# Differential and stick-breaking attention, PEER expert layers and a recurrent block

A Trainium2 kernel in Tile, and a series of changes to it. Each change is traced through the code, then its result is given.

`Stream` loads weight tiles by DMA from the Sync queue into three `raw` buffers; Scalar and Vector split each into a rounded part `hi` and a remainder `lo`, and three matmuls per product recover the precision. `layer0` and `layer1` project on TensorE while `Background` advances generator-based attention heads one step per `tick()`. `peer` writes its hidden rows to DRAM in `H` and the routing weights to `G`, then a second stage multiplies the two row by row and accumulates the value rows in four PSUM banks. `block2` joins attention with a linear recurrence and ends in an MLP. Slots of each pool tag and tracked tile dependencies order the engines, and the body runs under `tc.manual_schedule()`.

## The inputs

The reference program's inputs, by name, type and shape:

~~~text
x: float32 [1, 256, 1024]
ln_g: float32 [2, 2, 1024]
ln_b: float32 [2, 2, 1024]
w_qkv_a: float32 [1, 1024, 3072]
w_o_a: float32 [1, 1024, 1024]
lambda_qk_a: float32 [1, 4, 64]
subln_g_a: float32 [1, 128]
w_kv_b: float32 [1024, 2048]
w_q_b: float32 [1, 1024, 1024]
w_o_b: float32 [1, 1024, 1024]
peer_w_q: float32 [2, 1024, 1024]
peer_sub_keys: float32 [2, 8, 2, 128, 64]
peer_u: float32 [2, 16384, 1024]
peer_v: float32 [2, 16384, 1024]
attn_pre_norm_2: float32 [1, 1024]
attn_post_norm_2: float32 [1, 1024]
w_in_2: float32 [1, 1024, 7168]
conv_w_2: float32 [1, 4, 1024]
conv_b_2: float32 [1, 1024]
w_rg_a_2: float32 [1, 4, 256, 256]
b_rg_a_2: float32 [1, 1024]
w_rg_i_2: float32 [1, 4, 256, 256]
b_rg_i_2: float32 [1, 1024]
lru_lambda_2: float32 [1, 1024]
w_branch_attn_2: float32 [1, 1024, 1024]
w_branch_lru_2: float32 [1, 1024, 1024]
w_out_2: float32 [1, 1024, 1024]
mlp_pre_norm_2: float32 [1, 1024]
mlp_post_norm_2: float32 [1, 1024]
w_mlp_up_2: float32 [1, 1024, 4096]
w_mlp_down_2: float32 [1, 4096, 1024]
~~~

## The kernel

This version passes the check below. Parts that the changes do not touch are left out, as marked.

~~~python
import math
from contextlib import ExitStack
import numpy as np
import concourse.bass as bass
import concourse.tile as tile
from concourse import mybir
F32 = mybir.dt.float32
F32R = mybir.dt.float32r
F16 = mybir.dt.float16
U16 = mybir.dt.uint16
I32 = mybir.dt.int32
AF = mybir.ActivationFunctionType
ALU = mybir.AluOpType
AX = mybir.AxisListType
P = 128
D = 1024
T = 256
NB = 2
KD = D // P
ALPHA = (2.0 * 2) ** 0.25
NEG = -1e30
LOWEST = -3.4028234663852886e38
GSCALE = 2.0 ** 14
PQ_EVERY = 6
PARTS = 3
DEFER = 6
ROUTE_US = 1.45
GSPLIT = 112
class Stream:
    def __init__(self, nc, raw, parts, srcs, ahead, split_ahead):
        self.nc, self.raw, self.parts, self.srcs = nc, raw, parts, srcs
        self.ahead, self.split_ahead = ahead, split_ahead
        self.loaded, self.cut, self.used = [], [], 0
        self.own = {}
    def load(self, upto):
        while len(self.loaded) < min(upto, len(self.srcs)):
            i = len(self.loaded)
            t = self.raw.tile([P, 1024], F32, tag="raw", name=f"raw{i}")
            self.nc.sync.dma_start(t, self.srcs[i])
            self.loaded.append(t)
    def split(self, upto, oldest):
        while len(self.cut) < min(upto, len(self.srcs)):
            i = len(self.cut)
            if i in self.own:
                pool, n = self.own[i], f"d{i}"
            else:
                if sum(j not in self.own for j in range(oldest, i + 1)) > PARTS:
                    return
                pool, n = self.parts, ""
            self.load(i + 1)
            raw = self.loaded[i]
            hi = pool.tile([P, 1024], F32R, tag="hi" + n, name=f"hi{i}")
            lo = pool.tile([P, 1024], F32R, tag="lo" + n, name=f"lo{i}")
            self.nc.scalar.copy(hi, raw)
            self.nc.vector.tensor_sub(lo, raw, hi)
            self.loaded[i] = None
            self.cut.append((hi, lo))
    def next(self, held=0):
        i = self.used
        self.used += 1
        self.load(i + 1 + self.ahead)
        self.split(i + 1 + self.split_ahead, i - held)
        got = self.cut[i]
        self.cut[i] = None
        return got
    def keep(self, first, count, pool):
        for i in range(self.used + first, self.used + first + count):
            assert i >= len(self.cut)
            self.own[i] = pool
class Background:
    def __init__(self):
        self.live, self.owed, self.taken = [], {}, 0
    def add(self, gen):
        self.live.append(gen)
    def two_banks(self):
        while self.taken == 2:
            yield
        self.taken += 1
    def tick(self, budget=0.0):
        self.taken = 0
        for g in list(self.live):
            spent = self.owed.pop(g, 0.0)
            while spent < budget or budget == 0.0:
                try:
                    cost = next(g)
                except StopIteration:
                    self.live.remove(g)
                    break
                if cost is None or budget == 0.0:
                    spent = budget
                    break
                spent += cost
            if g in self.live:
                self.owed[g] = spent - budget
    def drain(self):
        while self.live:
            self.tick()
class Kernel:
    def __init__(self, tc, ctx, a):
        self.tc, self.ctx, self.a = tc, ctx, a
        self.nc = tc.nc
        self.bg = Background()
        self.const = ctx.enter_context(tc.tile_pool(name="const", bufs=1))
        self.psp = ctx.enter_context(tc.tile_pool(name="psp", bufs=1, space=bass.MemoryType.PSUM))
        self.dram = ctx.enter_context(tc.tile_pool(name="dram", bufs=1, space=bass.MemoryType.DRAM))
        raw = ctx.enter_context(tc.tile_pool(name="raw", bufs=3))
        parts = ctx.enter_context(tc.tile_pool(name="parts", bufs=PARTS))
        self.st = Stream(self.nc, raw, parts, self.plan(), 2, 2)
        self.n = 0
        c = self.const
        self.xh = c.tile([P, KD, T], F32R, tag="xh", name="xh")
        self.xl = c.tile([P, KD, T], F32R, tag="xl", name="xl")
        self.ident = c.tile([P, P], F32, tag="ident", name="ident")
        self.nc.sync.dma_start(self.ident, a["c_ident"])
    def ps(self, tag):
        self.n += 1
        return self.psp.tile([P, 512], F32, tag=tag, name=f"ps_{tag}{self.n}", bufs={"acc": 4, "h": 2, "m": 2}[tag])
    def mm3(self, out, lh, ll, rh, rl, start, stop):
        mm = self.nc.tensor.matmul
        mm(out, lh, rh, start=start, stop=False)
        mm(out, lh, rl, start=False, stop=False)
        mm(out, ll, rh, start=False, stop=stop)
    def part(self, hi, lo, src):
        self.nc.scalar.copy(hi, src)
        self.nc.vector.tensor_sub(lo, src, hi)
    def proj_t(self, xh, xl):
        hi, lo = self.st.next()
        hi = hi.rearrange("p (k n) -> p k n", k=KD)
        lo = lo.rearrange("p (k n) -> p k n", k=KD)
        o = self.ps("h")[:, :T]
        for k in range(KD):
            self.mm3(o, hi[:, k], lo[:, k], xh[:, k], xl[:, k], k == 0, k == KD - 1)
        return o
    def mm_n(self, acc, xh, xl, hi, lo, start, stop):
        mm = self.nc.tensor.matmul
        for x, w, a, b in ((xh, hi, start, False), (xh, lo, False, False), (xl, hi, False, stop)):
            for half in range(2):
                mm(acc[half], x, w[:, half * 512 : half * 512 + 512], start=a, stop=b)
    def proj_n(self, xh, xl, count, pool, ready=None):
        defer = min(DEFER, count - 2)
        self.st.keep(count - defer, defer, pool)
# ... lines 142 to 158 left out
        return acc
    def proj_half(self, xh, xl, dst):
        acc = [self.ps("h") for _ in range(NB)]
        mm = self.nc.tensor.matmul
        for j in range(4):
            hi, lo = self.st.next()
            for k in range(2):
                kk = 2 * j + k
                w = slice(k * 512, k * 512 + 512)
                for b in range(NB):
                    t = slice(b * P, b * P + P)
                    self.mm3(acc[b], xh[:, kk, t], xl[:, kk, t], hi[:, w], lo[:, w], kk == 0, kk == KD - 1)
            if j < 3:
                self.bg.tick()
        for b in range(NB):
            self.nc.scalar.copy(dst[:, b], acc[b])
        self.bg.tick()
    def rsqrt(self, pool, out, v, eps, scale=1.0):
        nc = self.nc
        x, y, z = (pool.tile([P, 1], F32, tag=f"rs_{c}", name=f"rs{c}{self.n}") for c in "xyz")
# ... lines 179 to 186 left out
    def bcast(self, pool, src, tag):
        t = pool.tile([P, D], F32, tag=tag, name=f"{tag}{self.n}")
        self.n += 1
        self.nc.sync.dma_start(t, src.unsqueeze(0).to_broadcast([P, D]))
        return t
    def gains(self, pool, tag, *srcs):
        t = pool.tile([P, len(srcs), D], F32, tag=tag, name=f"gains{self.n}")
        self.n += 1
        for i, src in enumerate(srcs):
            self.nc.sync.dma_start(t[:, i], src.unsqueeze(0).to_broadcast([P, D]))
        return [t[:, i] for i in range(len(srcs))]
    def transposed(self, b, src):
        for h in range(2):
            ps = self.ps("m")
# ... lines 201 to 206 left out
    def ln_stats(self, pool, b, acc, x):
        nc = self.nc
        y = pool.tile([P, D], F32, tag="ln_y", name=f"lny{self.n}", bufs=2)
        st = pool.tile([P, 2, 6], F32, tag="ln_s", name=f"lns{self.n}", bufs=2)
        mv = pool.tile([P, 2], F32, tag="ln_m", name=f"lnm{self.n}", bufs=2)
        r = pool.tile([P, 1], F32, tag="ln_r", name=f"lnr{self.n}", bufs=2)
# ... lines 213 to 220 left out
    def ln_apply(self, out, y, mean, r, g, beta):
        for h in range(2):
            s = slice(h * 512, h * 512 + 512)
            self.nc.vector.scalar_tensor_tensor(y[:, s], y[:, s], mean, g[:, s], ALU.subtract, ALU.mult)
            self.nc.vector.scalar_tensor_tensor(out[:, s], y[:, s], r, beta[:, s], ALU.mult, ALU.add)
    def layer_norm(self, pool, acc, x, g, beta, after=None):
        self.ln_apply(x[:, 0], *self.ln_stats(pool, 0, acc[0], x), g, beta)
        u0 = after(0) if after else x[:, 0]
        s1 = self.ln_stats(pool, 1, acc[1], x)
        self.transposed(0, u0)
        self.ln_apply(x[:, 1], *s1, g, beta)
        self.transposed(1, after(1) if after else x[:, 1])
# ... lines 233 to 252 left out
    def plan_peer(self, layer):
        a, out, n = self.a, [], 0
        for i in range(P):
            if i % PQ_EVERY == 0 and n < 8:
                out.append(a["peer_w_q"][layer * 8 + n])
                n += 1
            out.append(a["peer_u"][layer, i])
        return out + [a["peer_v"][layer, i] for i in range(P)]
    def layer0(self, pool_x):
        nc, tc, a = self.nc, self.tc, self.a
        with ExitStack() as ctx:
            one = ctx.enter_context(tc.tile_pool(name="l0", bufs=1))
            two = ctx.enter_context(tc.tile_pool(name="l0b", bufs=2))
            nc.scalar.preload_act_table_set("natural_log_exp_and_others")
            xt = one.tile([P, KD, T], F32, tag="xt", name="xt0")
            for i in range(4):
                nc.scalar.dma_start(xt[:, 2 * i : 2 * i + 2], a["xT"][:, 2 * i : 2 * i + 2])
                if i == 0:
                    self.st.load(1)
                self.part(self.xh[:, 2 * i : 2 * i + 2], self.xl[:, 2 * i : 2 * i + 2], xt[:, 2 * i : 2 * i + 2])
            self.st.split(2, 0)
            cos = one.tile([P, T], F32, tag="cos", name="cos0")
            sin = one.tile([P, T], F32, tag="sin", name="sin0")
            nc.sync.dma_start(cos, a["c_cos"])
            nc.sync.dma_start(sin, a["c_sin"])
            ones = one.tile([P, P], F32, tag="ones", name="ones0")
            nc.gpsimd.memset(ones, 1.0 / P)
            eps = one.tile([P, 1], F32, tag="eps", name="eps0")
            nc.gpsimd.memset(eps, 1e-5)
            lp = one.tile([P, 4, 64], F32, tag="lp", name="lp0")
            nc.sync.dma_start(lp.rearrange("p a b -> p (a b)"), a["lam"].unsqueeze(0).to_broadcast([P, 256]))
            gcol = one.tile([P, 1], F32, tag="gcol", name="gcol0")
            nc.sync.dma_start(gcol, a["subln"])
            nc.vector.tensor_scalar(gcol, gcol, 0.8, None, ALU.mult)
            lprod = one.tile([P, 2, 64], F32, tag="lprod", name="lprod0")
            ls = one.tile([P, 2], F32, tag="ls", name="ls0")
            lam = one.tile([P, 1], F32, tag="lamc", name="lam0")
            nc.vector.tensor_tensor(lprod, lp[:, 0:4:2], lp[:, 1:4:2], ALU.mult)
            nc.vector.tensor_reduce(ls, lprod, AX.X, ALU.add)
            nc.scalar.activation(ls, ls, AF.Exp)
            nc.vector.tensor_tensor(lam, ls[:, 0:1], ls[:, 1:2], ALU.subtract)
            nc.vector.tensor_scalar(lam, lam, 0.8 - 0.6 * math.exp(0.0), None, ALU.add)
            x = pool_x.tile([P, NB, D], F32, tag="x", name="x0")
            oh = one.tile([P, KD, T], F32R, tag="oh", name="oh0")
            ol = one.tile([P, KD, T], F32R, tag="ol", name="ol0")
            v = one.tile([P, NB, D], F32, tag="v", name="v0")
            halves, past, done = set(), set(), set()
            def rope(ab):
                mc = two.tile([P, 2, T], F32, tag="mc", name=f"mc{self.n}")
                ms = two.tile([P, 2, T], F32, tag="ms", name=f"ms{self.n}")
                r = two.tile([P, 2, T], F32, tag="rr", name=f"rr{self.n}", bufs=4)
                self.n += 1
                nc.gpsimd.tensor_tensor(mc, ab, cos.unsqueeze(1).to_broadcast([P, 2, T]), ALU.mult)
                nc.vector.tensor_tensor(ms, ab, sin.unsqueeze(1).to_broadcast([P, 2, T]), ALU.mult)
                yield
                nc.vector.tensor_tensor(r[:, 0], mc[:, 0], ms[:, 1], ALU.subtract)
                nc.vector.tensor_tensor(r[:, 1], mc[:, 1], ms[:, 0], ALU.add)
                yield r
            def scores(q, k):
                s = [self.ps("acc") for _ in range(4)]
                for qb in range(NB):
                    for ab in range(2):
                        for m in range(4):
                            rows = slice(32 * m, 32 * m + 32)
                            nc.tensor.matmul(
                                s[m][:, P * qb : P * qb + P * (qb + 1)],
                                q[rows, ab, qb * P : qb * P + P],
                                k[rows, ab, : P * (qb + 1)],
                                start=ab == 0,
                                stop=ab == 1,
                                tile_position=(32 * m, 0),
                            )
                return s
            def head(h, s):
                blocks = (slice(0, P), slice(P, 3 * P))
                p = two.tile([P, 2, 3 * P], F32, tag="p", name=f"p{h}", bufs=3)
                aa = two.tile([P, 3, P], F32, tag="aa", name=f"aa{h}", bufs=3)
                mx = two.tile([P, 2, 2], F32, tag="mx", name=f"mx{h}", bufs=4)
                sm = two.tile([P, 2, 2], F32, tag="sm", name=f"sm{h}", bufs=4)
                for m in range(2):
                    late = s[m][:64, 64:448].rearrange("p (a b) -> p a b", b=64)[:, 0:5:4]
                    nc.vector.memset(late, NEG)
                    for qb in range(NB):
                        nc.vector.tensor_reduce(mx[:, qb, m : m + 1], s[m][:, blocks[qb]], AX.X, ALU.max)
                nc.vector.tensor_scalar(mx, mx, -0.125, None, ALU.mult)
# ... lines 338 to 362 left out
                ast = two.tile([P, 3 * P], F32, tag="ast", name=f"ast{h}", bufs=6)
                nc.scalar.copy(ast, at[:, : 3 * P])
                yield
                while h // 4 not in halves:
                    yield
                yield from self.bg.two_banks()
                o = self.ps("m")[:, :T]
                dv = slice(h * P, h * P + P)
                nc.tensor.matmul(o, v[:, 0, dv], ast[:, :T], start=True, stop=False)
                nc.tensor.matmul(o[:, P:T], v[:, 1, dv], ast[:, T:], start=False, stop=True)
                yield
                sq = two.tile([P, T], F32, tag="sq", name=f"sq{h}")
                of = two.tile([P, T], F32, tag="of", name=f"of{h}")
                nc.scalar.activation(sq, o, AF.Square)
                nc.scalar.copy(of, o)
                yield
                yield from self.bg.two_banks()
                ms = self.ps("m")[:, :T]
                nc.tensor.matmul(ms, ones, sq, start=True, stop=True)
                yield
                rs = two.tile([P, T], F32, tag="rs", name=f"rs{h}")
                nc.scalar.activation(rs, ms, AF.Ln, bias=eps)
                nc.scalar.activation(rs, rs, AF.Exp, scale=-0.5)
                nc.vector.scalar_tensor_tensor(of, of, gcol, rs, ALU.mult, ALU.mult)
                yield
                self.part(oh[:, h], ol[:, h], of)
                done.add(h)
            def group(g, qab, kab):
                parts = [rope(qab), rope(kab)]
                for r in parts:
                    next(r)
                yield
                q, k = (next(r) for r in parts)
                yield
                s = scores(q, k)
                self.bg.add(head(2 * g, s[:2]))
                self.bg.add(head(2 * g + 1, s[2:]))
            def qk_group(g):
                qab = two.tile([P, 2, T], F32, tag="qab", name=f"qab{g}")
                kab = two.tile([P, 2, T], F32, tag="kab", name=f"kab{g}")
                for i in range(4):
                    o = self.proj_t(self.xh, self.xl)
                    nc.scalar.copy((qab, kab)[i // 2][:, i % 2], o)
                    self.bg.tick()
                self.bg.add(group(g, qab, kab))
            self.proj_half(self.xh, self.xl, v[:, :, :512])
            halves.add(0)
            nc.sync.dma_start(x, a["x"].rearrange("(b p) d -> p b d", p=P))
            for g in range(4):
                qk_group(g)
            self.proj_half(self.xh, self.xl, v[:, :, 512:])
            halves.add(1)
            gb, bb = self.gains(one, "xt", a["ln_g"][0, 0], a["ln_b"][0, 0])
            acc = self.proj_n(oh, ol, KD, one, lambda k: k in done and len(past) == 8)
            self.layer_norm(two, acc, x, gb, bb)
            return x
    def layer1(self, spill):
        nc, tc, a = self.nc, self.tc, self.a
        mm = nc.tensor.matmul
        with ExitStack() as ctx:
            one = ctx.enter_context(tc.tile_pool(name="l1", bufs=1))
            two = ctx.enter_context(tc.tile_pool(name="l1b", bufs=2))
            nc.scalar.preload_act_table_set("natural_log_exp_and_others")
            W = 3 * P
            mask = one.tile([P, W], F32, tag="mask", name="mask1")
            nc.sync.dma_start(mask, a["c_mask1"])
            tri = one.tile([P, 2, P], F32, tag="tri", name="tri1")
            nc.sync.dma_start(tri, a["c_tri"])
            v = one.tile([P, NB, D], F32, tag="v", name="v1")
            oh = one.tile([P, KD, T], F32R, tag="oh", name="oh1")
            ol = one.tile([P, KD, T], F32R, tag="ol", name="ol1")
            x = one.tile([P, NB, D], F32, tag="x", name="x1")
            halves, past, done = set(), set(), set()
            def head(c, hh, z):
                n = f"1{c}{hh}"
                f32 = lambda t: two.tile([P, W], F32, tag=t, name=t + n)
                zm = two.tile([P, W], F32, tag="zm", name="zm" + n, bufs=4)
                nc.vector.tensor_tensor(zm, z[:, :W], mask, ALU.add)
                e = f32("e")
                nc.scalar.activation(e, zm, AF.Abs)
                nc.scalar.activation(e, e, AF.Exp, scale=-1.0)
                nc.scalar.activation(e, e, AF.Ln, bias=1.0)
                yield
                sp = f32("sp")
                nc.vector.scalar_tensor_tensor(sp, zm, 0.0, e, ALU.max, ALU.add)
                yield
                r = self.ps("acc")
                mm(r[:, :W], tri[:, 0], sp, start=True, stop=False)
                mm(r[:, P : 2 * P], tri[:, 1], sp[:, 2 * P :], start=False, stop=True)
                yield
                w = two.tile([P, W], F32, tag="w", name="w" + n, bufs=10)
                nc.vector.tensor_tensor(w, zm, r[:, :W], ALU.subtract)
                nc.scalar.activation(w, w, AF.Exp)
                past.add((c, hh))
                yield
                while c // 4 not in halves:
                    yield
                yield from self.bg.two_banks()
                o = self.ps("m")[:, :T]
                dv = slice(c * P, c * P + P)
                mm(o, v[:, 0, dv], w[:, :T], start=True, stop=False)
                mm(o[:, P:T], v[:, 1, dv], w[:, T:], start=False, stop=True)
                yield
                rows = slice(64 * hh, 64 * hh + 64)
                self.part(oh[rows, c], ol[rows, c], o[rows])
                done.add((c, hh))
            def chunk(c, k, q):
                zs = [self.ps("acc") for _ in range(2)]
                for hh in range(2):
                    r = slice(64 * hh, 64 * hh + 64)
                    mm(zs[hh][:, :T], k[r, :P], q[r], start=True, stop=True, tile_position=(64 * hh, 0))
                for hh in range(2):
                    r = slice(64 * hh, 64 * hh + 64)
                    mm(zs[hh][:, T:W], k[r, P:], q[r, P:], start=True, stop=True, tile_position=(64 * hh, 0))
                for hh in range(2):
                    self.bg.add(head(c, hh, zs[hh]))
# ... lines 479 to 481 left out
            for c in range(KD):
                k, q = (two.tile([P, T], F32, tag=t, name=f"{t}1{c}") for t in "kq")
# ... lines 484 to 491 left out
            bb = self.bcast(one, a["ln_b"][1, 0], "lnb")
            acc = self.proj_n(oh, ol, KD, one, lambda c: {(c, 0), (c, 1)} <= done and len(past) == 16)
            self.layer_norm(two, acc, x, gb, bb)
            nc.sync.dma_start(spill, x)
    def peer(self, layer, spill, begin):
        nc, tc, a = self.nc, self.tc, self.a
        mm = nc.tensor.matmul
        H = self.dram.tile([P, P, T], F32, tag="H", name=f"H{layer}", bufs=1)
        gctx = ExitStack()
        lctx = ExitStack()
        parts = ((gctx, GSPLIT, P), (lctx, 0, GSPLIT))
        G = []
        for c, first, end in parts:
            gp = c.enter_context(tc.tile_pool(name=f"g{layer}{first}", bufs=1, side="right"))
            G.append((gp.tile([P, end - first, T], F32, tag="G", name=f"G{layer}{first}"), first, end))
        with ExitStack() as ctx:
            one = ctx.enter_context(tc.tile_pool(name=f"u1{layer}", bufs=1))
            two = ctx.enter_context(tc.tile_pool(name=f"u2{layer}", bufs=2))
            iota4 = one.tile([P, P, 4], F16, tag="iota4", name=f"iota4{layer}")
            iotak = one.tile([P, 16, 8], F16, tag="iotak", name=f"iotak{layer}")
            nc.sync.dma_start(iota4, a["c_iota4"])
            nc.sync.dma_start(iotak, a["c_iotak"])
            IX = [one.tile([P, 2, 16, 8], U16, tag=f"ix{b}", name=f"ix{layer}{b}") for b in range(NB)]
            PO = [one.tile([P, 16, 8], U16, tag=f"po{b}", name=f"po{layer}{b}") for b in range(NB)]
            GS = [one.tile([P, 16, 8], F32, tag=f"gs{b}", name=f"gs{layer}{b}") for b in range(NB)]
            IDT = [one.tile([P, T], F16, tag=f"idt{c}", name=f"idt{layer}{c}") for c in range(2)]
            GH = one.tile([P, T], F16, tag="gh", name=f"gh{layer}")
            GL = one.tile([P, T], F16, tag="gl", name=f"gl{layer}")
            ready = {}
            def top16(vals, idx, src, w):
                nc.vector.max(vals[:, :8], src)
                nc.vector.max_index(idx[0], vals[:, :8], src)
                nc.vector.match_replace(w, vals[:, :8], src, LOWEST)
                nc.vector.max(vals[:, 8:], w)
                nc.vector.max_index(idx[1], vals[:, 8:], w)
            def routing():
                for h in range(8):
# ... lines 529 to 538 left out
                    for b in range(NB):
                        vt = one.tile([P, 2, 16], F32, tag="vt", name=f"vt{layer}{h}{b}")
                        scr = one.tile([P, 512], F32, tag="scr", name=f"scr{layer}{h}{b}")
# ... lines 542 to 551 left out
                        gs = one.tile([P, 16], F32, tag="gs16", name=f"gs16{layer}{h}{b}")
# ... lines 553 to 560 left out
                for b in range(NB):
                    gm = one.tile([P, 1, 8], F32, tag="gm", name=f"gm{layer}{b}")
# ... lines 563 to 568 left out
                for b in range(NB):
                    sm = one.tile([P, 8], F32, tag="gsum", name=f"gsum{layer}{b}")
# ... lines 571 to 574 left out
                    for c in range(2):
                        pu = one.tile([P, 16, 8], U16, tag="pu", name=f"pu{layer}{b}{c}")
                        pf = one.tile([P, 16, 8], F16, tag="pf", name=f"pf{layer}{b}{c}")
                        xf = one.tile([P, 16, 8], F16, tag="xf", name=f"xf{layer}{b}{c}")
# ... lines 579 to 584 left out
                        idf = one.tile([P, 16, 8], F32, tag=f"idf{c}", name=f"idf{layer}{b}{c}")
                        yield 0.5
                        for k in (0, 8):
                            e = one.tile([P, 8, 16, 8], F16, tag="scr", name=f"e{layer}{b}{c}{k}")
# ... lines 589 to 612 left out
                    gsc = one.tile([P, P], F32, tag="gsc", name=f"gsc{layer}{b}")
# ... lines 614 to 618 left out
                for q in range(T // 4 + 2):
                    if q < T // 4:
                        t = slice(4 * q, 4 * q + 4)
                        oh1 = one.tile([P, P, 4], F16, tag="oh1", name=f"oh1{layer}{q}")
                        oh[q] = two.tile([P, 3, P, 4], F16, tag="oh3", name=f"oh3{layer}{q}", bufs=3)
# ... lines 624 to 628 left out
                    if q >= 2:
                        g, o = q - 2, oh.pop(q - 2)
                        ps = self.ps("acc")
                        for j in range(4):
                            out = ps[:, j * P : j * P + P]
                            mm(out, o[:, 0, :, j], o[:, 1, :, j], start=True, stop=False)
                            mm(out, o[:, 0, :, j], o[:, 2, :, j], start=False, stop=True)
                        for gt, first, end in G:
                            nc.scalar.activation(
                                gt[:, :, 4 * g : 4 * g + 4],
                                ps.rearrange("p (t i) -> p i t", t=4)[:, first:end],
                                AF.Copy,
                                scale=1.0 / GSCALE,
                            )
# ... lines 643 to 645 left out
            def store(i):
                if i in hs:
                    nc.sync.dma_start(H[:, 2 * i : 2 * i + 2], hs.pop(i))
            n = 0
            for i in range(P):
                if i % PQ_EVERY == 0 and n < 8:
                    o = self.proj_t(self.xh, self.xl)
                    qt = two.tile([P, T], F32, tag="qt", name=f"qt{layer}{n}")
                    sk = two.tile([P, P], F32, tag="sk", name=f"sk{layer}{n}")
# ... lines 655 to 658 left out
                    self.bg.tick(ROUTE_US)
                o = self.proj_t(self.xh, self.xl)
                if i % 2 == 0:
                    hs[i // 2] = two.tile([P, 2, T], F32, tag="hs", name=f"hs{layer}{i}")
# ... lines 663 to 668 left out
        with ExitStack() as ctx:
            two = ctx.enter_context(tc.tile_pool(name=f"v2{layer}", bufs=4, reuse_waits="tile"))
            hl, wl = [], []
            last = P - DEFER
            lp = None
            def weigh():
                i = len(wl)
                while len(hl) < min(i // 2 + 3, P // 2):
                    hl.append(two.tile([P, 2, T], F32, tag="hl", name=f"hl{layer}{len(hl)}"))
                    nc.sync.dma_start(hl[-1], H[:, 2 * len(hl) - 2 : 2 * len(hl)])
                w = two.tile([P, T], F32, tag="wf", name=f"wf{layer}{i}", bufs=2)
                pool, n = (two, "") if i < last else (lp, str(i))
                wh, wo = (pool.tile([P, T], F32R, tag=t + n, name=f"{t}{layer}{i}") for t in ("wh", "wo"))
                g, first, _ = G[0 if i >= GSPLIT else 1]
                nc.vector.tensor_tensor(w, g[:, i - first], hl[i // 2][:, i % 2], ALU.mult)
                wl.append((wh, wo))
                return wh, wo, w
            for i in range(2):
                self.part(*weigh())
            acc = [[self.ps("acc") for _ in range(2)] for _ in range(NB)]
            held = []
            for i in range(P):
                if i == GSPLIT:
                    lctx.close()
                    lp = lctx.enter_context(tc.tile_pool(name=f"ln{layer}", bufs=1, side="right", reuse_waits="tile"))
                    self.st.keep(last - i, DEFER, lp)
                    xr = lp.tile([P, NB, D], F32, tag="xr", name=f"xr{layer}")
                    nc.sync.dma_start(xr, spill)
                    gb, bb = self.gains(lp, "gains", a["ln_g"][layer, 1], a["ln_b"][layer, 1])
                    extra = begin(lp)
                more = weigh() if i + 2 < P else None
                hi, lo = self.st.next()
                if more:
                    self.part(*more)
                wh, wo = wl[i]
                for b in range(NB):
                    t = slice(b * P, b * P + P)
                    job = (acc[b], wh[:, t], wo[:, t], hi, lo, i == 0, i == P - 1)
                    if b == 0 or i < last:
                        self.mm_n(*job)
                    else:
                        held.append(job)
            for job in held:
                self.mm_n(*job)
            self.layer_norm(lp, acc, xr, gb, bb, extra(xr) if extra else None)
            nc.sync.dma_start(spill, xr)
            lctx.close()
            gctx.close()
    def mean_square(self, pool, out, halves, eps, tag):
        nc = self.nc
        junk = pool.tile([P, 512], F32, tag="ms_j", name=f"msj{tag}", bufs=2)
        ss = pool.tile([P, 2], F32, tag="ms_s", name=f"mss{tag}", bufs=2)
        for h in range(2):
            nc.scalar.activation(junk, halves[h], AF.Square, accum_out=ss[:, h : h + 1])
        nc.vector.tensor_tensor(ss[:, 0:1], ss[:, 0:1], ss[:, 1:2], ALU.add)
        self.rsqrt(pool, out, ss[:, 0:1], eps, 1.0 / D)
    def pre_norm(self, pool, b, x, gain, tag):
        r = pool.tile([P, 1], F32, tag="pn_r", name=f"pnr{tag}{b}", bufs=2)
        u = pool.tile([P, D], F32, tag="pn_u", name=f"pnu{tag}{b}", bufs=2)
# ... lines 728 to 732 left out
    def post_norm(self, pool, b, acc, x, gain, tag):
        r = pool.tile([P, 1], F32, tag="qn_r", name=f"qnr{tag}{b}", bufs=2)
        u = pool.tile([P, D], F32, tag="qn_u", name=f"qnu{tag}{b}", bufs=2)
# ... lines 736 to 740 left out
    def softplus_neg(self, pool, out, lam):
        nc = self.nc
        e, y, y2, acc = (pool.tile([P, KD], F32, tag=f"sp_{c}", name=f"sp_{c}") for c in ("e", "y", "y2", "a"))
# ... lines 744 to 756 left out
    def block2(self, spill):
# ... lines 758 to 760 left out
        keep = outer.enter_context(tc.tile_pool(name="b2o", bufs=1))
        with ExitStack() as ctx:
            one = ctx.enter_context(tc.tile_pool(name="b2", bufs=1))
            two = ctx.enter_context(tc.tile_pool(name="b2b", bufs=2))
            W = 3 * P
            mask = one.tile([P, W], F32, tag="mask", name="mask2")
            nc.sync.dma_start(mask, a["c_mask2"])
            cos = one.tile([P, NB, 16], F32, tag="cos", name="cos2")
            sin = one.tile([P, NB, 16], F32, tag="sin", name="sin2")
            nc.sync.dma_start(cos, a["c_cos2"])
            nc.sync.dma_start(sin, a["c_sin2"])
            cv = one.tile([P, KD, 8], F32, tag="cv", name="cv2")
            nc.sync.dma_start(cv, a["cols2"])
            nc.scalar.preload_act_table(AF.Exp)
            decay = one.tile([P, KD], F32, tag="decay", name="decay2")
            lam = one.tile([P, KD], F32, tag="lam", name="lam2")
# ... lines 777 to 779 left out
            qk = [one.tile([P, NB, D], F32, tag=t, name=t) for t in ("qn", "kn")]
            v = keep.tile([P, NB, D], F32, tag="vh", name="v2")
            ah = one.tile([P, KD, T], F32R, tag="ah", name="ah2")
            al = one.tile([P, KD, T], F32R, tag="al", name="al2")
            def rope(t, half):
                for b in range(NB):
                    z = t[:, b, half * 512 : half * 512 + 512].rearrange("p (h d) -> p h d", h=4)
                    x1, x2 = z[:, :, :16], z[:, :, 16:32]
                    c, s = (y[:, b : b + 1].to_broadcast([P, 4, 16]) for y in (cos, sin))
                    m = [one.tile([P, 4, 16], F32, tag=f"rm{j}", name=f"rm{j}{self.n}{b}") for j in range(4)]
                    for o, (i, j) in zip(m, ((x1, c), (x2, s), (x2, c), (x1, s))):
                        nc.vector.tensor_tensor(o, i, j, ALU.mult)
                    nc.vector.tensor_tensor(x1, m[0], m[1], ALU.subtract)
                    nc.vector.tensor_tensor(x2, m[2], m[3], ALU.add)
                self.n += 1
            blocks = (slice(0, P), slice(P, W))
            finished = set()
            def head(h):
                n = f"2{h}"
                d = slice(h * P, h * P + P)
                yield from self.bg.two_banks()
                pt = self.ps("m")
                for i in range(2):
                    for b in range(NB):
                        c = (2 * i + b) * P
                        nc.tensor.transpose(pt[:, c : c + P], qk[i][:, b, d], self.ident)
                yield
                th = two.tile([P, 2, T], F32, tag="th", name="th" + n)
                nc.scalar.copy(th.rearrange("p a b -> p (a b)"), pt)
                yield
                s = self.ps("acc")
                for qb in range(NB):
                    q, k = slice(qb * P, qb * P + P), slice(0, (qb + 1) * P)
                    mm(s[:, blocks[qb]], th[:, 0, q], th[:, 1, k], start=True, stop=True)
                yield
                sm = two.tile([P, W], F32, tag="sm", name="sm" + n)
                p = two.tile([P, W], F32, tag="p", name="p" + n)
                mx = two.tile([P, 2], F32, tag="mx", name="mx" + n)
                su = two.tile([P, 2], F32, tag="su", name="su" + n)
                nc.vector.tensor_tensor(sm, s[:, :W], mask, ALU.add)
                scale = P ** -0.5
                for qb in range(NB):
                    nc.vector.tensor_reduce(mx[:, qb : qb + 1], sm[:, blocks[qb]], AX.X, ALU.max)
                nc.vector.tensor_scalar(mx, mx, -scale, None, ALU.mult)
                for qb in range(NB):
                    nc.scalar.activation(
                        p[:, blocks[qb]], sm[:, blocks[qb]], AF.Exp, bias=mx[:, qb : qb + 1], scale=scale, accum_out=su[:, qb : qb + 1]
                    )
                yield
                nc.vector.reciprocal(su, su)
                for qb in range(NB):
                    nc.vector.tensor_scalar(p[:, blocks[qb]], p[:, blocks[qb]], su[:, qb : qb + 1], None, ALU.mult)
                yield
                yield from self.bg.two_banks()
                at = self.ps("m")
                for i in range(3):
                    c = slice(i * P, i * P + P)
                    nc.tensor.transpose(at[:, c], p[:, c], self.ident)
                yield
                pt = two.tile([P, W], F32, tag="pt", name="pt" + n, bufs=9)
                nc.scalar.copy(pt, at[:, :W])
                yield
                while not loaded:
                    yield
                yield from self.bg.two_banks()
                o = self.ps("m")[:, :T]
                mm(o, v[:, 0, d], pt[:, :T], start=True, stop=False)
                mm(o[:, P:T], v[:, 1, d], pt[:, T:], start=False, stop=True)
                yield
                self.part(ah[:, h], al[:, h], o)
                finished.add(h)
            def heads(first):
                for h in range(first, first + 4):
                    self.bg.add(head(h))
                    yield
                    yield
# ... lines 856 to 864 left out
            xc = one.tile([P, KD, T], F32, tag="xc", name="xc2")
            rr = one.tile([P, KD, T], F32, tag="rr", name="rr2")
            ii = one.tile([P, KD, T], F32, tag="ii", name="ii2")
            gg = one.tile([P, KD, T], F32, tag="gg", name="gg2")
            ga = one.tile([P, KD, T], F32, tag="ga", name="ga2")
            gl = one.tile([P, KD, T], F32, tag="gl", name="gl2")
            ya = one.tile([P, KD, T], F32, tag="ya", name="ya2")
            for half in range(2):
                ch = one.tile([P, 4, T], F32R, tag="ch", name=f"ch{half}")
                cl = one.tile([P, 4, T], F32R, tag="cl", name=f"cl{half}")
                for j in range(4):
                    c = half * 4 + j
                    o = self.proj_t(self.xh, self.xl)
                    xp = two.tile([P, T + 3], F32, tag="xp", name=f"xp{c}")
# ... lines 879 to 904 left out
            def lru():
# ... lines 906 to 913 left out
                aa = [two.tile([P, T], F32, tag="aa", name=f"aa{c}", bufs=KD) for c in range(KD)]
                for c in range(KD):
# ... lines 916 to 918 left out
                    m = two.tile([P, T], F32, tag="m2", name=f"m2{c}")
# ... lines 920 to 935 left out
            lh = one.tile([P, KD, T], F32R, tag="qn", name="lh2")
            ll = one.tile([P, KD, T], F32R, tag="kn", name="ll2")
# ... lines 938 to 949 left out
            mh = keep.tile([P, KD, T], F32R, tag="vh", name="mh2")
            ml = keep.tile([P, KD, T], F32R, tag="vl", name="ml2")
# ... lines 952 to 956 left out
        with tc.tile_pool(name="b2n", bufs=1, reuse_waits="tile") as two:
            x = two.tile([P, NB, D], F32, tag="x", name="x2")
# ... lines 959 to 968 left out
        with ExitStack() as ctx:
            one = ctx.enter_context(tc.tile_pool(name="mlp", bufs=1))
            two = ctx.enter_context(tc.tile_pool(name="mlpb", bufs=2))
            F = 32
            uh = one.tile([P, F, T], F32R, tag="uh", name="uh2")
            ul = one.tile([P, F, T], F32R, tag="ul", name="ul2")
            x = one.tile([P, NB, D], F32, tag="x", name="x3")
            nc.sync.dma_start(x, spill)
            gain = self.bcast(one, a["mlp_post_norm_2"][0], "gain")
            for c in range(F):
                r = two.tile([P, T], F32, tag="r", name=f"r{c}")
# ... lines 980 to 986 left out
def body(tc, a, stop="all"):
    nc = tc.nc
    with ExitStack() as ctx:
        ctx.enter_context(tc.manual_schedule())
        k = Kernel(tc, ctx, a)
        with tc.tile_pool(name="xa", bufs=1) as px:
# ... lines 993 to 996 left out
            spill = k.dram.tile([P, NB, D], F32, tag="xs", name="xs")
# ... lines 998 to 1006 left out
        def begin(pool):
            (pre,) = k.gains(pool, "pre", a["attn_pre_norm_2"][0])
            return lambda x: lambda b: k.pre_norm(pool, b, x[:, b], pre, "b")
# ... lines 1010 to 1014 left out
def layout(i):
# ... lines 1016 to 1018 left out
    r["x"] = x
    r["xT"] = np.ascontiguousarray(x.T.reshape(KD, P, T).transpose(1, 0, 2))
    def cols(w):
        return np.ascontiguousarray(w.reshape(KD, P, -1, P).transpose(2, 1, 0, 3)).reshape(-1, P, KD * P)
    def rows(w):
        return np.ascontiguousarray(w.reshape(-1, P, D))
    def halves(w):
        return np.ascontiguousarray(w.reshape(4, 2, P, 2, 512).transpose(3, 0, 2, 1, 4)).reshape(8, P, D)
    w = i["w_qkv_a"][0]
    order = []
    for g in range(4):
        for base in (0, D):
            for half in range(2):
                order += [base + (4 * g + m) * 64 + half * 32 + d for m in range(4) for d in range(32)]
    r["w_qk0"] = cols(w[:, np.array(order)])
    r["w_v0"] = halves(w[:, 2 * D :])
    r["w_o0"] = rows(i["w_o_a"][0])
    r["lam"] = i["lambda_qk_a"][0].reshape(-1)
    r["subln"] = i["subln_g_a"][0].reshape(P, 1)
    r["ln_g"], r["ln_b"] = i["ln_g"], i["ln_b"]
    pos = np.arange(T, dtype=f)
    inv = (f(10000.0) ** (-np.arange(0, 64, 2, dtype=f) / f(64))).astype(f)
    ang = (pos[:, None] * inv[None, :]).astype(f)
    r["c_cos"] = np.ascontiguousarray(np.tile(np.cos(ang).T, (4, 1))).astype(f)
    r["c_sin"] = np.ascontiguousarray(np.tile(np.sin(ang).T, (4, 1))).astype(f)
    r["c_ident"] = np.eye(P, dtype=f)
    r["c_iota4"] = np.tile(np.repeat(np.arange(P), 4).reshape(1, P, 4), (P, 1, 1)).astype(np.float16)
    r["c_iotak"] = np.tile(np.repeat(np.arange(16), 8).reshape(1, 16, 8), (P, 1, 1)).astype(np.float16)
    w = i["w_kv_b"]
    r["w_k1"] = cols(w[:, :D])
    r["w_v1"] = halves(w[:, D:])
    r["w_q1"] = cols(i["w_q_b"][0])
    r["w_o1"] = rows(i["w_o_b"][0])
    k, q = np.arange(P)[:, None], np.arange(P)[None, :]
    strict = np.where(k < q, 0.0, NEG).astype(f)
    r["c_mask1"] = np.concatenate([strict, np.zeros((P, P), f), strict], 1)
    r["c_tri"] = np.stack([(k >= q).astype(f), np.ones((P, P), f)], 1)
# ... lines 1056 to 1079 left out
def kernel(**inputs):
# ... lines 1081 to 1084 left out
    a = {k: nc.dram_tensor(k, v.shape, mybir.dt.from_np(v.dtype), kind="ExternalInput").ap() for k, v in arrays.items()}
    a["out"] = nc.dram_tensor("out", (T, D), F32, kind="ExternalOutput").ap()
# ... lines 1087 to 1091 left out
~~~

## The check

Each version is built for the chip and then run in the instruction-level simulator with its race detector on. The run must end, and the outputs must be finite and agree with the reference within bounds. A version can fail by a data race (a PSUM bank conflict among them), a semaphore race, a deadlock, NaN or inf, wrong values, a read of memory that it has not written, or a refusal by the build. The simulator fills memory that was never written with NaN and refuses most reads of bytes that still belong to an earlier tile. Tile gives a tile its slot at its first write; tiles of one tag take their slots in the order in which the code first writes them, while other ready work may be reordered; a deadlock over slots is found when the kernel is built.

## Change 1, to the kernel above

~~~diff
--- before.py
+++ after.py
@@ -25,7 +25,6 @@
 PARTS = 3
 DEFER = 6
 ROUTE_US = 1.45
-GSPLIT = 112
 class Stream:
     def __init__(self, nc, raw, parts, srcs, ahead, split_ahead):
         self.nc, self.raw, self.parts, self.srcs = nc, raw, parts, srcs
@@ -498,12 +497,8 @@
         mm = nc.tensor.matmul
         H = self.dram.tile([P, P, T], F32, tag="H", name=f"H{layer}", bufs=1)
         gctx = ExitStack()
-        lctx = ExitStack()
-        parts = ((gctx, GSPLIT, P), (lctx, 0, GSPLIT))
-        G = []
-        for c, first, end in parts:
-            gp = c.enter_context(tc.tile_pool(name=f"g{layer}{first}", bufs=1, side="right"))
-            G.append((gp.tile([P, end - first, T], F32, tag="G", name=f"G{layer}{first}"), first, end))
+        gp = gctx.enter_context(tc.tile_pool(name=f"g{layer}", bufs=1, side="right"))
+        G = gp.tile([P, P, T], F32, tag="G", name=f"G{layer}")
         with ExitStack() as ctx:
             one = ctx.enter_context(tc.tile_pool(name=f"u1{layer}", bufs=1))
             two = ctx.enter_context(tc.tile_pool(name=f"u2{layer}", bufs=2))
@@ -633,13 +628,9 @@
                             out = ps[:, j * P : j * P + P]
                             mm(out, o[:, 0, :, j], o[:, 1, :, j], start=True, stop=False)
                             mm(out, o[:, 0, :, j], o[:, 2, :, j], start=False, stop=True)
-                        for gt, first, end in G:
-                            nc.scalar.activation(
-                                gt[:, :, 4 * g : 4 * g + 4],
-                                ps.rearrange("p (t i) -> p i t", t=4)[:, first:end],
-                                AF.Copy,
-                                scale=1.0 / GSCALE,
-                            )
+                        nc.scalar.activation(
+                            G[:, :, 4 * g : 4 * g + 4], ps.rearrange("p (t i) -> p i t", t=4), AF.Copy, scale=1.0 / GSCALE
+                        )
                     yield 1.34
             self.bg.add(routing())
             hs = {}
@@ -667,39 +658,39 @@
             store(P // 2 - 1)
             self.bg.drain()
         with ExitStack() as ctx:
-            two = ctx.enter_context(tc.tile_pool(name=f"v2{layer}", bufs=4, reuse_waits="tile"))
+            two = ctx.enter_context(tc.tile_pool(name=f"v2{layer}", bufs=3, reuse_waits="tile"))
             hl, wl = [], []
-            last = P - DEFER
-            lp = None
             def weigh():
                 i = len(wl)
                 while len(hl) < min(i // 2 + 3, P // 2):
                     hl.append(two.tile([P, 2, T], F32, tag="hl", name=f"hl{layer}{len(hl)}"))
                     nc.sync.dma_start(hl[-1], H[:, 2 * len(hl) - 2 : 2 * len(hl)])
                 w = two.tile([P, T], F32, tag="wf", name=f"wf{layer}{i}", bufs=2)
-                pool, n = (two, "") if i < last else (lp, str(i))
-                wh, wo = (pool.tile([P, T], F32R, tag=t + n, name=f"{t}{layer}{i}") for t in ("wh", "wo"))
-                g, first, _ = G[0 if i >= GSPLIT else 1]
-                nc.vector.tensor_tensor(w, g[:, i - first], hl[i // 2][:, i % 2], ALU.mult)
+                wh, wo = (two.tile([P, T], F32R, tag=t, name=f"{t}{layer}{i}", bufs=DEFER + 3) for t in ("wh", "wo"))
+                nc.vector.tensor_tensor(w, G[:, i], hl[i // 2][:, i % 2], ALU.mult)
                 wl.append((wh, wo))
                 return wh, wo, w
             for i in range(2):
                 self.part(*weigh())
             acc = [[self.ps("acc") for _ in range(2)] for _ in range(NB)]
+            last = P - DEFER
             held = []
             for i in range(P):
-                if i == GSPLIT:
-                    lctx.close()
-                    lp = lctx.enter_context(tc.tile_pool(name=f"ln{layer}", bufs=1, side="right", reuse_waits="tile"))
-                    self.st.keep(last - i, DEFER, lp)
+                more = []
+                while len(wl) < min(P, i + 3 + min(i // 16, DEFER)):
+                    more.append(weigh())
+                if i == last - 2:
+                    assert len(wl) == P
+                    gctx.close()
+                    lp = gctx.enter_context(tc.tile_pool(name=f"ln{layer}", bufs=1, side="right", reuse_waits="tile"))
+                    self.st.keep(2, DEFER, lp)
                     xr = lp.tile([P, NB, D], F32, tag="xr", name=f"xr{layer}")
                     nc.sync.dma_start(xr, spill)
                     gb, bb = self.gains(lp, "gains", a["ln_g"][layer, 1], a["ln_b"][layer, 1])
                     extra = begin(lp)
-                more = weigh() if i + 2 < P else None
                 hi, lo = self.st.next()
-                if more:
-                    self.part(*more)
+                for m in more:
+                    self.part(*m)
                 wh, wo = wl[i]
                 for b in range(NB):
                     t = slice(b * P, b * P + P)
@@ -712,7 +703,6 @@
                 self.mm_n(*job)
             self.layer_norm(lp, acc, xr, gb, bb, extra(xr) if extra else None)
             nc.sync.dma_start(spill, xr)
-            lctx.close()
             gctx.close()
     def mean_square(self, pool, out, halves, eps, tag):
         nc = self.nc
~~~

The change makes `G` one tile, issues `weigh()` up to `DEFER` rows further ahead with `DEFER + 3` buffers for `wh` and `wo`, and swaps `G`'s pool for the `ln` pool at `i == last - 2`. Two things are to be checked: whether every `G` read is issued before `gctx.close()`, and whether the `wf`, `hl`, `wh` and `wo` slots cover all tiles live at once.

`P` is 128 and `DEFER` is 6, so `last` is 122 and the swap stands at `i == 120`. Only `weigh()` reads `G`, and the `while` above the swap fills `wl` to `min(P, i + 3 + min(i // 16, DEFER))`. At `i = 119` that is 119 + 3 + 6 = 128, so every multiply by `G[:, i]` is issued before `gctx.close()`. `self.st.keep(2, DEFER, lp)` names value rows 122 to 127; the `next()` of row 119 cut rows up to 121, so the assert in `keep` holds too.

A trip calls `weigh()` twice only where `i // 16` steps, at 16, 32, 48, 64, 80 and 96. The trip before has issued its `part`, so two `wf` slots suffice. Row n reads `hl[n // 2]` and loads up to `hl[n // 2 + 2]`: three tiles, three slots.

`part` in trip i reaches row i + 8 at most. Rows i to i + 8 fill the nine `wh` and `wo` slots, and row i - 1 has had both its `mm_n` calls. The six held rows see no later write.

Verdict: it passes the check.

Result: the version passed the check.

## Change 2, to the kernel above

~~~diff
--- before.py
+++ after.py
@@ -267,10 +267,13 @@
             xt = one.tile([P, KD, T], F32, tag="xt", name="xt0")
             for i in range(4):
                 nc.scalar.dma_start(xt[:, 2 * i : 2 * i + 2], a["xT"][:, 2 * i : 2 * i + 2])
-                if i == 0:
-                    self.st.load(1)
-                self.part(self.xh[:, 2 * i : 2 * i + 2], self.xl[:, 2 * i : 2 * i + 2], xt[:, 2 * i : 2 * i + 2])
-            self.st.split(2, 0)
+                if i < 2:
+                    self.st.load(i + 1)
+            for i in range(4):
+                sl = (slice(None), slice(2 * i, 2 * i + 2))
+                self.part(self.xh[sl], self.xl[sl], xt[sl])
+                if i < 2:
+                    self.st.split(i + 1, 0)
             cos = one.tile([P, T], F32, tag="cos", name="cos0")
             sin = one.tile([P, T], F32, tag="sin", name="sin0")
             nc.sync.dma_start(cos, a["c_cos"])
~~~

The change issues all four `xt` loads and the first two weight loads before any split, then interleaves the `xh`/`xl` parts with `self.st.split(i + 1, 0)`. Two things are to be checked: whether the `raw` and `parts` slots cover the tiles loaded and split before the first `next()`, and whether every slice of `xh` and `xl` is written from its own `xt` slice before `proj_half` reads it.

`raw` has three buffers and `parts` has `PARTS`, also three. The first loop calls `load(1)` and `load(2)`, so two raw tiles are loaded. In the second loop `split(1, 0)` counts one pair and `split(2, 0)` counts two, both within `PARTS`, and the inner `self.load(i + 1)` finds its tile already there. The first `next()` adds raw tile 2 and pair 2, which makes three of three. Raw tile 3 comes with the second `next()` and takes the slot of tile 0, whose copy and subtraction `split(1, 0)` has issued.

Each `sl` is planes `2 * i` and `2 * i + 1`, so four trips write planes 0 to 7 of `xh` and `xl`. Trip i reads the same two planes of `xt`, filled by their own DMA in the first loop, and the copy waits for that write as a tracked dependency. `proj_half` is called after all four trips and reads `xh[:, kk, t]` with `kk = 2 * j + k`, again 0 to 7, so no plane is read unwritten.

Verdict: it passes the check.

Result: the version passed the check.

## Change 3, on top of change 2

~~~diff
--- before.py
+++ after.py
@@ -300,31 +300,31 @@
             ol = one.tile([P, KD, T], F32R, tag="ol", name="ol0")
             v = one.tile([P, NB, D], F32, tag="v", name="v0")
             halves, past, done = set(), set(), set()
-            def rope(ab):
-                mc = two.tile([P, 2, T], F32, tag="mc", name=f"mc{self.n}")
-                ms = two.tile([P, 2, T], F32, tag="ms", name=f"ms{self.n}")
-                r = two.tile([P, 2, T], F32, tag="rr", name=f"rr{self.n}", bufs=4)
-                self.n += 1
-                nc.gpsimd.tensor_tensor(mc, ab, cos.unsqueeze(1).to_broadcast([P, 2, T]), ALU.mult)
-                nc.vector.tensor_tensor(ms, ab, sin.unsqueeze(1).to_broadcast([P, 2, T]), ALU.mult)
-                yield
-                nc.vector.tensor_tensor(r[:, 0], mc[:, 0], ms[:, 1], ALU.subtract)
-                nc.vector.tensor_tensor(r[:, 1], mc[:, 1], ms[:, 0], ALU.add)
+            def rope(o, n):
+                sw = two.tile([P, T], F32, tag="sw", name=f"sw{n}")
+                mc = two.tile([P, T], F32, tag="mc", name=f"mc{n}")
+                r = two.tile([P, T], F32, tag="rr", name=f"rr{n}", bufs=4)
+                for q in range(4):
+                    to, src = slice(32 * q, 32 * q + 32), slice(32 * (q ^ 1), 32 * (q ^ 1) + 32)
+                    nc.scalar.copy(sw[to], o[src])
+                nc.vector.tensor_tensor(mc, o, cos, ALU.mult)
+                nc.gpsimd.tensor_tensor(sw, sw, sin, ALU.mult)
+                yield
+                nc.vector.tensor_tensor(r, mc, sw, ALU.add)
                 yield r
             def scores(q, k):
-                s = [self.ps("acc") for _ in range(4)]
+                s = [self.ps("acc") for _ in range(2)]
                 for qb in range(NB):
-                    for ab in range(2):
-                        for m in range(4):
-                            rows = slice(32 * m, 32 * m + 32)
-                            nc.tensor.matmul(
-                                s[m][:, P * qb : P * qb + P * (qb + 1)],
-                                q[rows, ab, qb * P : qb * P + P],
-                                k[rows, ab, : P * (qb + 1)],
-                                start=ab == 0,
-                                stop=ab == 1,
-                                tile_position=(32 * m, 0),
-                            )
+                    for m in range(2):
+                        rows = slice(64 * m, 64 * m + 64)
+                        nc.tensor.matmul(
+                            s[m][:, P * qb : P * qb + P * (qb + 1)],
+                            q[rows, qb * P : qb * P + P],
+                            k[rows, : P * (qb + 1)],
+                            start=True,
+                            stop=True,
+                            tile_position=(64 * m, 0),
+                        )
                 return s
             def head(h, s):
                 blocks = (slice(0, P), slice(P, 3 * P))
@@ -390,29 +390,22 @@
                 yield
                 self.part(oh[:, h], ol[:, h], of)
                 done.add(h)
-            def group(g, qab, kab):
-                parts = [rope(qab), rope(kab)]
-                for r in parts:
-                    next(r)
-                yield
+            def chunk(h, parts):
                 q, k = (next(r) for r in parts)
                 yield
-                s = scores(q, k)
-                self.bg.add(head(2 * g, s[:2]))
-                self.bg.add(head(2 * g + 1, s[2:]))
-            def qk_group(g):
-                qab = two.tile([P, 2, T], F32, tag="qab", name=f"qab{g}")
-                kab = two.tile([P, 2, T], F32, tag="kab", name=f"kab{g}")
-                for i in range(4):
-                    o = self.proj_t(self.xh, self.xl)
-                    nc.scalar.copy((qab, kab)[i // 2][:, i % 2], o)
+                self.bg.add(head(h, scores(q, k)))
+            def qk_head(h):
+                parts = []
+                for i in "qk":
+                    parts.append(rope(self.proj_t(self.xh, self.xl), f"{i}0{h}"))
+                    next(parts[-1])
                     self.bg.tick()
-                self.bg.add(group(g, qab, kab))
+                self.bg.add(chunk(h, parts))
             self.proj_half(self.xh, self.xl, v[:, :, :512])
             halves.add(0)
             nc.sync.dma_start(x, a["x"].rearrange("(b p) d -> p b d", p=P))
-            for g in range(4):
-                qk_group(g)
+            for h in range(KD):
+                qk_head(h)
             self.proj_half(self.xh, self.xl, v[:, :, 512:])
             halves.add(1)
             gb, bb = self.gains(one, "xt", a["ln_g"][0, 0], a["ln_b"][0, 0])
@@ -1028,12 +1021,7 @@
     def halves(w):
         return np.ascontiguousarray(w.reshape(4, 2, P, 2, 512).transpose(3, 0, 2, 1, 4)).reshape(8, P, D)
     w = i["w_qkv_a"][0]
-    order = []
-    for g in range(4):
-        for base in (0, D):
-            for half in range(2):
-                order += [base + (4 * g + m) * 64 + half * 32 + d for m in range(4) for d in range(32)]
-    r["w_qk0"] = cols(w[:, np.array(order)])
+    r["w_qk0"] = cols(w[:, : 2 * D].reshape(D, 2, KD, P).transpose(0, 2, 1, 3).reshape(D, 2 * D))
     r["w_v0"] = halves(w[:, 2 * D :])
     r["w_o0"] = rows(i["w_o_a"][0])
     r["lam"] = i["lambda_qk_a"][0].reshape(-1)
@@ -1043,7 +1031,7 @@
     inv = (f(10000.0) ** (-np.arange(0, 64, 2, dtype=f) / f(64))).astype(f)
     ang = (pos[:, None] * inv[None, :]).astype(f)
     r["c_cos"] = np.ascontiguousarray(np.tile(np.cos(ang).T, (4, 1))).astype(f)
-    r["c_sin"] = np.ascontiguousarray(np.tile(np.sin(ang).T, (4, 1))).astype(f)
+    r["c_sin"] = np.ascontiguousarray(np.concatenate([-np.sin(ang).T, np.sin(ang).T] * 2)).astype(f)
     r["c_ident"] = np.eye(P, dtype=f)
     r["c_iota4"] = np.tile(np.repeat(np.arange(P), 4).reshape(1, P, 4), (P, 1, 1)).astype(np.float16)
     r["c_iotak"] = np.tile(np.repeat(np.arange(16), 8).reshape(1, 16, 8), (P, 1, 1)).astype(np.float16)
~~~

The change handles layer 0's queries and keys one head at a time, with `rope` reading the projection's PSUM tile and weight columns and `c_sin` laid out to match. Two things are to be checked: whether the `sw` and `mc` slots cover every tile written before `chunk` issues its readers, and whether the `w_qk0` order, the quadrant swap and the signs in `c_sin` give the same rotation.

`sw` and `mc` are allocated without `bufs=`, so each tag has the two slots of `two`. `qk_head(0)` writes the q and k tiles. Their reader, `nc.vector.tensor_tensor(r, mc, sw, ALU.add)`, is issued by `chunk(0)`, which is added after that call's last `self.bg.tick()`. `qk_head(1)` runs `next(parts[-1])` before its first tick, so its `nc.scalar.copy(sw[to], o[src])` writes a third `sw` tile with both slots held and the adds still later in the code.

The body runs under `tc.manual_schedule()`, and the Trainium skill's PSUM page states that the Vector queue is strict FIFO. Ahead of the adds stands the new q's `mc` multiply, which needs a third `mc` slot that only those adds free. The copy waits for the add, the add waits behind the multiply, and the multiply waits for the add. The `mc` shortage is a second fault; the `sw` copies precede it in `rope`. Later `split` copies stall behind them on Scalar, so `raw` fills.

The layouts do agree: `32 * (q ^ 1)` pairs the halves of each 64-row block, with minus sine on the first.

Verdict: it deadlocks.

Result: the version deadlocked.

~~~text
DeadlockException: Deadlock detected!
Tile swq01_323 (needed by I-326, InstTensorCopy from kernel.py::309) is waiting for a slot of tag 'sw' of pool 'l0b' (bufs=2); all of that tag's slots are held by swk00_283, swq00_243.
Tile raw12_489 (needed by I-490, InstDMACopy from kernel.py::39) is waiting for a slot of tag 'raw' of pool 'raw' (bufs=3); all of that tag's slots are held by raw10_380, raw11_437, raw9_334.
If the tiles on a line above must be live at the same time, raise bufs= for their tag or give some of them another tag.
  line 1078, in kernel: with tile.TileContext(nc) as tc:
~~~

## Change 4, on top of change 2

~~~diff
--- before.py
+++ after.py
@@ -300,31 +300,31 @@
             ol = one.tile([P, KD, T], F32R, tag="ol", name="ol0")
             v = one.tile([P, NB, D], F32, tag="v", name="v0")
             halves, past, done = set(), set(), set()
-            def rope(ab):
-                mc = two.tile([P, 2, T], F32, tag="mc", name=f"mc{self.n}")
-                ms = two.tile([P, 2, T], F32, tag="ms", name=f"ms{self.n}")
-                r = two.tile([P, 2, T], F32, tag="rr", name=f"rr{self.n}", bufs=4)
-                self.n += 1
-                nc.gpsimd.tensor_tensor(mc, ab, cos.unsqueeze(1).to_broadcast([P, 2, T]), ALU.mult)
-                nc.vector.tensor_tensor(ms, ab, sin.unsqueeze(1).to_broadcast([P, 2, T]), ALU.mult)
-                yield
-                nc.vector.tensor_tensor(r[:, 0], mc[:, 0], ms[:, 1], ALU.subtract)
-                nc.vector.tensor_tensor(r[:, 1], mc[:, 1], ms[:, 0], ALU.add)
+            def rope(o, n):
+                sw = two.tile([P, T], F32, tag="sw", name=f"sw{n}", bufs=4)
+                mc = two.tile([P, T], F32, tag="mc", name=f"mc{n}", bufs=4)
+                r = two.tile([P, T], F32, tag="rr", name=f"rr{n}", bufs=4)
+                for q in range(4):
+                    to, src = slice(32 * q, 32 * q + 32), slice(32 * (q ^ 1), 32 * (q ^ 1) + 32)
+                    nc.scalar.copy(sw[to], o[src])
+                nc.vector.tensor_tensor(mc, o, cos, ALU.mult)
+                nc.gpsimd.tensor_tensor(sw, sw, sin, ALU.mult)
+                yield
+                nc.vector.tensor_tensor(r, mc, sw, ALU.add)
                 yield r
             def scores(q, k):
-                s = [self.ps("acc") for _ in range(4)]
+                s = [self.ps("acc") for _ in range(2)]
                 for qb in range(NB):
-                    for ab in range(2):
-                        for m in range(4):
-                            rows = slice(32 * m, 32 * m + 32)
-                            nc.tensor.matmul(
-                                s[m][:, P * qb : P * qb + P * (qb + 1)],
-                                q[rows, ab, qb * P : qb * P + P],
-                                k[rows, ab, : P * (qb + 1)],
-                                start=ab == 0,
-                                stop=ab == 1,
-                                tile_position=(32 * m, 0),
-                            )
+                    for m in range(2):
+                        rows = slice(64 * m, 64 * m + 64)
+                        nc.tensor.matmul(
+                            s[m][:, P * qb : P * qb + P * (qb + 1)],
+                            q[rows, qb * P : qb * P + P],
+                            k[rows, : P * (qb + 1)],
+                            start=True,
+                            stop=True,
+                            tile_position=(64 * m, 0),
+                        )
                 return s
             def head(h, s):
                 blocks = (slice(0, P), slice(P, 3 * P))
@@ -374,8 +374,8 @@
                 nc.tensor.matmul(o, v[:, 0, dv], ast[:, :T], start=True, stop=False)
                 nc.tensor.matmul(o[:, P:T], v[:, 1, dv], ast[:, T:], start=False, stop=True)
                 yield
-                sq = two.tile([P, T], F32, tag="sq", name=f"sq{h}")
-                of = two.tile([P, T], F32, tag="of", name=f"of{h}")
+                sq = two.tile([P, T], F32, tag="sq", name=f"sq{h}", bufs=4)
+                of = two.tile([P, T], F32, tag="of", name=f"of{h}", bufs=4)
                 nc.scalar.activation(sq, o, AF.Square)
                 nc.scalar.copy(of, o)
                 yield
@@ -390,29 +390,22 @@
                 yield
                 self.part(oh[:, h], ol[:, h], of)
                 done.add(h)
-            def group(g, qab, kab):
-                parts = [rope(qab), rope(kab)]
-                for r in parts:
-                    next(r)
-                yield
+            def chunk(h, parts):
                 q, k = (next(r) for r in parts)
                 yield
-                s = scores(q, k)
-                self.bg.add(head(2 * g, s[:2]))
-                self.bg.add(head(2 * g + 1, s[2:]))
-            def qk_group(g):
-                qab = two.tile([P, 2, T], F32, tag="qab", name=f"qab{g}")
-                kab = two.tile([P, 2, T], F32, tag="kab", name=f"kab{g}")
-                for i in range(4):
-                    o = self.proj_t(self.xh, self.xl)
-                    nc.scalar.copy((qab, kab)[i // 2][:, i % 2], o)
+                self.bg.add(head(h, scores(q, k)))
+            def qk_head(h):
+                parts = []
+                for i in "qk":
+                    parts.append(rope(self.proj_t(self.xh, self.xl), f"{i}0{h}"))
+                    next(parts[-1])
                     self.bg.tick()
-                self.bg.add(group(g, qab, kab))
+                self.bg.add(chunk(h, parts))
             self.proj_half(self.xh, self.xl, v[:, :, :512])
             halves.add(0)
             nc.sync.dma_start(x, a["x"].rearrange("(b p) d -> p b d", p=P))
-            for g in range(4):
-                qk_group(g)
+            for h in range(KD):
+                qk_head(h)
             self.proj_half(self.xh, self.xl, v[:, :, 512:])
             halves.add(1)
             gb, bb = self.gains(one, "xt", a["ln_g"][0, 0], a["ln_b"][0, 0])
@@ -1028,12 +1021,7 @@
     def halves(w):
         return np.ascontiguousarray(w.reshape(4, 2, P, 2, 512).transpose(3, 0, 2, 1, 4)).reshape(8, P, D)
     w = i["w_qkv_a"][0]
-    order = []
-    for g in range(4):
-        for base in (0, D):
-            for half in range(2):
-                order += [base + (4 * g + m) * 64 + half * 32 + d for m in range(4) for d in range(32)]
-    r["w_qk0"] = cols(w[:, np.array(order)])
+    r["w_qk0"] = cols(w[:, : 2 * D].reshape(D, 2, KD, P).transpose(0, 2, 1, 3).reshape(D, 2 * D))
     r["w_v0"] = halves(w[:, 2 * D :])
     r["w_o0"] = rows(i["w_o_a"][0])
     r["lam"] = i["lambda_qk_a"][0].reshape(-1)
@@ -1043,7 +1031,7 @@
     inv = (f(10000.0) ** (-np.arange(0, 64, 2, dtype=f) / f(64))).astype(f)
     ang = (pos[:, None] * inv[None, :]).astype(f)
     r["c_cos"] = np.ascontiguousarray(np.tile(np.cos(ang).T, (4, 1))).astype(f)
-    r["c_sin"] = np.ascontiguousarray(np.tile(np.sin(ang).T, (4, 1))).astype(f)
+    r["c_sin"] = np.ascontiguousarray(np.concatenate([-np.sin(ang).T, np.sin(ang).T] * 2)).astype(f)
     r["c_ident"] = np.eye(P, dtype=f)
     r["c_iota4"] = np.tile(np.repeat(np.arange(P), 4).reshape(1, P, 4), (P, 1, 1)).astype(np.float16)
     r["c_iotak"] = np.tile(np.repeat(np.arange(16), 8).reshape(1, 16, 8), (P, 1, 1)).astype(np.float16)
~~~

The change handles layer 0's queries and keys one head at a time, with new `w_qk0` and `c_sin` layouts and four buffers for `sw`, `mc`, `sq` and `of`. Two things are to be checked: whether the quadrant swap in `rope` agrees with the `w_qk0` and `c_sin` layouts, and whether each `sw` and `mc` slot's readers are issued before the write that reuses it.

The new `w_qk0` puts head h's 128 query columns in tile 2h and its key columns in tile 2h + 1, the order in which `qk_head` calls `proj_t`. Rows 0–31 and 32–63 of `o` are the halves x1 and x2 of one 64-column block, and rows 64–127 repeat this for the next. `32 * (q ^ 1)` exchanges the halves inside each block. `c_sin` is minus sine on the first half and sine on the second, so `r` holds x1 cos − x2 sin and x2 cos + x1 sin. `scores` contracts `slice(64 * m, 64 * m + 64)`, exactly one block.

Head h takes `sw` and `mc` tiles 2h and 2h + 1. Tile 2h + 2 is written at the start of `qk_head(h + 1)`, and the tick right after it steps `chunk(h)`, which issues both adds. Tile 2h + 4, the first to need tile 2h's slot, belongs to `qk_head(h + 2)`. At most three tiles await their adds against four slots, so every reader stands in the code before the write that reuses its slot. When `halves.add(1)` releases heads 4 to 7, each takes one `sq` and one `of` tile: four tiles, four slots.

Verdict: it passes the check.

Result: the version passed the check.

## Change 5, on top of change 4

~~~diff
--- before.py
+++ after.py
@@ -1021,7 +1021,12 @@
     def halves(w):
         return np.ascontiguousarray(w.reshape(4, 2, P, 2, 512).transpose(3, 0, 2, 1, 4)).reshape(8, P, D)
     w = i["w_qkv_a"][0]
-    r["w_qk0"] = cols(w[:, : 2 * D].reshape(D, 2, KD, P).transpose(0, 2, 1, 3).reshape(D, 2 * D))
+    order = []
+    for g in range(4):
+        for base in (0, D):
+            for half in range(2):
+                order += [base + (4 * g + m) * 64 + half * 32 + d for m in range(4) for d in range(32)]
+    r["w_qk0"] = cols(w[:, np.array(order)])
     r["w_v0"] = halves(w[:, 2 * D :])
     r["w_o0"] = rows(i["w_o_a"][0])
     r["lam"] = i["lambda_qk_a"][0].reshape(-1)
~~~

The change builds `w_qk0` from a column order grouped by four 64-column blocks and by 32-column halves, leaving `qk_head`, `rope` and `scores` as they are. Two things are to be checked: whether each `w_qk0` tile holds the query or key columns that `qk_head` takes it for, and whether its rows lie where the quadrant swap in `rope` and the 64-row slices in `scores` expect them.

`order` runs over `g`, then `base`, then `half`, and adds 128 columns each time. `cols` therefore gives four tiles per `g`: query first halves, query second halves, key first halves, key second halves. `qk_head(h)` takes the stream two tiles at a time, the first as q and the second as k. For head 0 the second tile has `base` 0 and `half` 1, so query columns 32–63, 96–127, 160–191 and 224–255 stand in for the keys. Head 1 gets two key tiles. No head multiplies a query by a key.

The rows are a second fault. Row `32 * m + d` belongs to block `4 * g + m`, so `32 * (q ^ 1)` exchanges two different blocks instead of two halves, and `slice(64 * m, 64 * m + 64)` contracts across two blocks. The tile's identity is wrong first, in the projection, before any rotation.

There are 16 tiles as in the version it starts from, and every slot count is unchanged, so nothing stalls. Layer 0's attention is formed from the wrong products, and the outputs are wrong.

Verdict: it gives wrong values.

Result: the version gave wrong values.

~~~text
output 0 (1, 256, 1024): relative error 8.371e-01 (under 2e-2 is asked for); farthest at (0, 194, 953): -3.0708110332489014 for 4.544577121734619
~~~

## Change 6, on top of change 1

~~~diff
--- before.py
+++ after.py
@@ -658,6 +658,7 @@
             store(P // 2 - 1)
             self.bg.drain()
         with ExitStack() as ctx:
+            one = ctx.enter_context(tc.tile_pool(name=f"v1{layer}", bufs=1, reuse_waits="tile"))
             two = ctx.enter_context(tc.tile_pool(name=f"v2{layer}", bufs=3, reuse_waits="tile"))
             hl, wl = [], []
             def weigh():
@@ -665,7 +666,7 @@
                 while len(hl) < min(i // 2 + 3, P // 2):
                     hl.append(two.tile([P, 2, T], F32, tag="hl", name=f"hl{layer}{len(hl)}"))
                     nc.sync.dma_start(hl[-1], H[:, 2 * len(hl) - 2 : 2 * len(hl)])
-                w = two.tile([P, T], F32, tag="wf", name=f"wf{layer}{i}", bufs=2)
+                w = one.tile([P, T], F32, tag="wf", name=f"wf{layer}{i}")
                 wh, wo = (two.tile([P, T], F32R, tag=t, name=f"{t}{layer}{i}", bufs=DEFER + 3) for t in ("wh", "wo"))
                 nc.vector.tensor_tensor(w, G[:, i], hl[i // 2][:, i % 2], ALU.mult)
                 wl.append((wh, wo))
~~~

The change opens a pool `one` with one buffer and moves the `wf` tile into it from `two`, where it had two buffers. Two things are to be checked: whether each `wf` tile's readers in `part` are issued before the next `weigh()` writes `wf`, and whether the `one` and `two` pools get their space only after the earlier tiles there are finished with.

`one` has one buffer, and `w` in `weigh()` is its `wf` tile. A trip first calls `weigh()` until `len(wl)` reaches `i + 3 + min(i // 16, DEFER)`, then `self.st.next()`, and only then `self.part(*m)` for each entry. Up to `i = 15` a trip makes one call, and its `part` precedes the next call. After that trip `len(wl)` is 18; at `i = 16` the target is 16 + 3 + 1 = 20, so rows 18 and 19 are weighed back to back.

Row 18's multiply takes the only slot. Row 19's multiply needs it, and it is freed once row 18's copy and `tensor_sub(lo, src, hi)` have read it. That subtraction is issued on Vector behind row 19's multiply, and the Trainium skill states that this queue is strict FIFO. Each waits for the other. Row 19 also reads `hl[9]`, so that slot stays held and the `hl` loads stop.

Both pools open after `self.bg.drain()` and the closing of the earlier stage's pools; the circle lies in `wf` alone.

Verdict: it deadlocks.

Result: the version deadlocked.

~~~text
DeadlockException: Deadlock detected!
Tile wf019_7997 (needed by I-8000, InstTensorTensor from kernel.py::671) is waiting for a slot of tag 'wf' of pool 'v10' (bufs=1); all of that tag's slots are held by wf018_7993.
Tile hl012_8023 (needed by I-8024, InstDMACopy from kernel.py::668) is waiting for a slot of tag 'hl' of pool 'v20' (bufs=3); all of that tag's slots are held by hl010_7941, hl011_7991, hl09_7891.
If the tiles on a line above must be live at the same time, raise bufs= for their tag or give some of them another tag.
  line 1078, in kernel: with tile.TileContext(nc) as tc:
~~~
